# A change to a kernel

A Trainium2 kernel in raw Bass. Each change is traced through the code before it is run; then its result is given, and at the end why.

## The inputs

From the reference program:

~~~python
D_MODEL = 1024
BATCH = 1
SEQ = 512
DEPTH = 1
GRID_W = 64
CTX_LEN = 256
N_DIR = 2
N_MOD = 6
NORM_EPS = 1e-6
RWKV_HEAD = 64
RWKV_HEADS = 8
D_RWKV = RWKV_HEADS * RWKV_HEAD
LORA_W = 64
LORA_A = 64
LORA_G = 128
RWKV_COLS = 3 * D_RWKV + LORA_W + LORA_A + LORA_G
GN_EPS = 64e-5
MLSTM_HEADS = 4
MLSTM_DQK = 64
MLSTM_DV = 128
D_MLSTM_QK = MLSTM_HEADS * MLSTM_DQK
D_MLSTM = MLSTM_HEADS * MLSTM_DV
MLSTM_CHUNK = 64
IN_SIZES = (RWKV_COLS, 2 * D_MLSTM_QK, D_MLSTM, N_DIR * MLSTM_HEADS, N_DIR * MLSTM_HEADS, D_MLSTM, D_MODEL, D_MODEL)
IN_COLS = RWKV_COLS + 2 * D_MLSTM_QK + 2 * D_MLSTM + 2 * N_DIR * MLSTM_HEADS + 2 * D_MODEL
PEER_HEADS = 8
N_KEYS = 128
N_EXPERTS = N_KEYS * N_KEYS
PEER_TOPK = 16
PEER_QDIM = 256
KEY_DIM = PEER_QDIM // 2
PEER_BLOCK = 128
kernel_name = "hybrid_rwkv7_mlstm_peer_dit_layer"
~~~

The reference program's inputs, by name, type and shape:

~~~text
x: float32 [1, 512, 1024]
c: float32 [1, 1024]
ctx: float32 [1, 256, 1024]
c_ctx: float32 [1024]
ada_w: float32 [1, 1024, 6144]
ada_b: float32 [1, 6144]
norm1_g: float32 [1, 1024]
w_in: float32 [1, 1024, 5392]
rwkv_conv: float32 [1, 3, 1792]
rwkv_w0: float32 [1, 2, 512]
rwkv_w_up: float32 [1, 2, 64, 512]
rwkv_a0: float32 [1, 2, 512]
rwkv_a_up: float32 [1, 2, 64, 512]
rwkv_g_up: float32 [1, 128, 512]
rwkv_k_k: float32 [1, 512]
rwkv_k_a: float32 [1, 512]
rwkv_r_k: float32 [1, 512]
rwkv_ln_w: float32 [1, 512]
rwkv_ln_b: float32 [1, 512]
mlstm_conv: float32 [1, 3, 512]
mlstm_i_b: float32 [1, 2, 4]
mlstm_f_b: float32 [1, 2, 4]
mlstm_norm_g: float32 [1, 512]
w_branch_a: float32 [1, 512, 1024]
w_branch_b: float32 [1, 512, 1024]
w_out: float32 [1, 1024, 1024]
norm2_g: float32 [1, 1024]
peer_wq: float32 [1, 1024, 2048]
peer_keys: float32 [1, 8, 2, 128, 128]
peer_u: float32 [1, 16384, 1024]
peer_v: float32 [1, 16384, 1024]
final_g: float32 [1024]
~~~

## The kernel

This version passes the check below. Parts that the changes do not touch are left out, as marked.

~~~python
from contextlib import ExitStack
import numpy as np
import concourse.bass as bass
from concourse import mybir
F32 = mybir.dt.float32
F32R = mybir.dt.float32r
U32 = mybir.dt.uint32
ALU = mybir.AluOpType
ACT = mybir.ActivationFunctionType
AX = mybir.AxisListType
P = 128
D = 1024
KT = D // P
TX, TC = 512, 256
GRID_W = 64
ROWS = TX // GRID_W
N_MOD = 6
# ... lines 18 to 21 left out
PAIRS = 4
C = 64
GN_EPS = 64e-5
DECAY = float(np.exp(-0.5))
MH = 4
DQK, DV = 64, 128
MC = 128
GROWS = 36
QK_TILES = 4
PH, NK, TOPK = 8, 128, 16
class Count:
    def __init__(self, eng, sem):
        self.eng, self.sem, self.n = eng, sem, 0
# ... lines 35 to 39 left out
    def __init__(self, sem, names):
        self.sem, self.names = sem, list(names)
# ... lines 42 to 54 left out
    def __init__(self):
        self.used = []
    def semaphore(self, nc, name):
        s = nc.alloc_semaphore(name)
        self.used.append(s)
        return s
# ... lines 61 to 64 left out
def alloc(nc, ctx, side="left"):
    def sb(name, shape, dt=F32):
        return ctx.enter_context(nc.sbuf_tensor(name, shape, dt, side=side))
    return sb
# ... lines 69 to 76 left out
def phase_front(nc, a, b, h_dram, block):
    with ExitStack() as ctx:
        sb = alloc(nc, ctx)
        def sem(name):
            return b.semaphore(nc, name)
        def psum(name, shape):
            return ctx.enter_context(nc.psum_tensor(name, shape, F32))
# ... lines 84 to 86 left out
        bias = sb("ada_bias", [P, N_MOD * KT])
        scale = sb("scale1", [P, 2, KT])
# ... lines 89 to 105 left out
        sq = flat_v[:, 0:4 * (TX + TC)].rearrange("p (s n t) -> p s n t", s=2, n=2)
# ... lines 107 to 116 left out
        sq_done, paired, sum_mm, root_done = sem("fr_sq"), sem("fr_paired"), sem("fr_sum"), sem("fr_root")
        ada_mm, row_out, turned_mm = sem("fr_ada_mm"), sem("fr_row_out"), sem("fr_turned")
        scaled, h_hi, h_lo, h_done = sem("fr_scaled"), sem("fr_h_hi"), sem("fr_h_lo"), sem("fr_h_done")
# ... lines 120 to 199 left out
        def _(act):
# ... lines 201 to 247 left out
            with act.Fori(0, n_r) as i:
                for k in range(2):
                    act.wait_ge(mm_done[k], i + 1)
                    t = i * 2 + k
                    act.activation(b.fX[:, bass.ds(t, 1), :], ps_x[:, k].unsqueeze(1), ACT.Copy,
                                   scale=cw[:, bass.ds(t, 1), 1]).then_inc(centre[k], 1)
                    act.activation(b.fC[:, bass.ds(t, 1), :], ps_c[k][:, 0:TC].unsqueeze(1), ACT.Copy,
                                   scale=cw[:, bass.ds(t, 1), 1]).then_inc(centre[k], 1)
                    round_weights(i + 1, k)
            for i in range(n_q):
                for k in range(2):
                    act.wait_ge(mm_done[k], n_r + i + 1)
                    t = 2 * i + k
                    act.activation(b.qX[:, t, :].rearrange("p (w r) -> p r w", r=ROWS),
                                   ps_x[:, k].rearrange("p (r w) -> p r w", w=GRID_W), ACT.Copy,
                                   scale=cq[:, t, 1:2]).then_inc(centre[k], 1)
# ... lines 264 to 326 left out
        def _(v):
# ... lines 328 to 413 left out
            v.tensor_tensor(b.mod[:, R_TILE * PER + PER:, 0], raw2[:], bias[:, R_TILE * PER + PER:], ALU.add).then_inc(b.front_end, 1)
HALF_DECAY = 0.5 * DECAY
LEVELS = [2, 4, 8, 16, 32]
M_NEG1_ST, M_STRICT, M_NEG_INCL, M_INCL, M_OFF = 0, 1, 2, 3, 4
N_MASKS = 4 + len(LEVELS)
def rwkv_masks():
    r = np.arange(C)
    out = np.zeros((C, 2, N_MASKS, C), np.float32)
    for z in range(2):
# ... lines 423 to 432 left out
        for n, size in enumerate(LEVELS):
            out[:, z, M_OFF + n] = 0.5 * (off(size) & t_s)
    return np.concatenate([out, out], 0)
class ScanEntry:
    def __init__(self, nc, b, tag, ginv):
        def sem(name):
            return b.semaphore(nc, name + tag)
        self.ginv = ginv
# ... lines 441 to 447 stand in the diff
        def sem(name):
            return b.semaphore(nc, name + tag)
# ... lines 450 to 456 left out
        ps_n = [ctx.enter_context(nc.psum_tensor(f"ps_rn{k}" + tag, [P, 512], F32)) for k in range(PAIRS)]
# ... lines 458 to 460 left out
        sq_in, sq_done, norm_mm, norm_max, norm_root = (sem("rwf_kk"), sem("rwf_sq"), sem("rwf_norm"),
                                                        sem("rwf_max"), sem("rwf_sqrt"))
# ... lines 463 to 474 stand in the diff
                act.activation(th[:, n % 2], ps[2 * (n % 2)][:, 0:T], ACT.Tanh, bias=half[:, z, c:c + 1],
                               scale=0.5).then_inc(th_done, 1)
                act.activation(b.qa[:, z, c, 0:T], ps[2 * (n % 2) + 1][:, 0:T], ACT.Tanh,
                               bias=half[:, 2 + z, c:c + 1], scale=0.5).then_inc(a_done, 1)
# ... lines 479 to 481 left out
                act.activation(w65[:, c, :, 1:] if z == 0 else w65[:, c, :, 0:C],
                               th[:, n % 2].rearrange("p (n t) -> p n t", t=C), ACT.Exp,
                               bias=b.eps[:, 2:3], scale=-HALF_DECAY).then_inc(dec_done, 1)
                if z == 1:
                    act.wait_ge(a_done, n + 1)
                    act.activation(b.ke[:, z, c, 0:T], b.qa[:, z, c, 0:T], ACT.Identity, bias=ka[:, 1, c:c + 1],
                                   scale=ka[:, 0, c:c + 1]).then_inc(line_act, 1)
# ... lines 489 to 496 stand in the diff
                z, c = units[n]
                if n >= 2:
# ... lines 499 to 505 left out
                project(n)
            for c in range(PAIRS):
# ... lines 508 to 521 stand in the diff
            for c in range(PAIRS):
                v.tensor_scalar(b.kk[:, c, 0:T], f[:, 4 + c, :], vecs[:, 4, c:c + 1], None, ALU.mult).then_inc(sq_in, 1)
            v.tensor_scalar(half[:], vecs[:, 0:4, :], 0.5, None, ALU.mult)
# ... lines 525 to 538 left out
            def rates(n):
# ... lines 540 to 542 left out
                    v.wait_ge(line_pool, n + 1)
                else:
                    v.wait_ge(line_act, n - PAIRS + 1)
# ... lines 546 to 551 stand in the diff
            m.then_inc(norm_max, 1)
            v.wait_ge(slot_done, 1)
            for n in range(2):
# ... lines 555 to 561 left out
            v.wait_ge(scanned, PAIRS)
            v.memset(w65[:, :, :, C:C + 1], 0.0).then_inc(slot_done, 1)
# ... lines 564 to 569 stand in the diff
                return v.reciprocal(entry.ginv[g][:, c], b.G[:, g, c, o:o + C])
            for g in range(2):
                entry.gi_s[g].start(v)
            for n in range(PAIRS, 2 * PAIRS):
                decay(n)
                m = inverse(0, n - PAIRS)
# ... lines 576 to 581 stand in the diff
def phase_rwkv_scan(nc, a, b, f, T, tag, need_out, block, entry):
    nch = T // C
    with ExitStack() as ctx:
        sb = alloc(nc, ctx)
        def sem(name):
            return b.semaphore(nc, name + tag)
        def each(name, shape):
            return [sb(f"{name}{g}" + tag, shape) for g in range(2)]
# ... lines 590 to 599 stand in the diff
                                           if x + str(s) != f"Y{LEVELS[-1]}"] + ["R", "U"] + ["O"] * need_out + ["S"]
        prep_names = ["p"] + ["rho"] * need_out + ["kf", "q", "k"]
        copy_names = ["vs", "pd"] + ["ro"] * need_out
        dve_names = (["tt_m", "td"] + ["bt"] * need_out + ["mt"]
                     + ["at"] * need_out + [x + str(s) for s in LEVELS for x in ("ti", "td")
                                          if x + str(s) != f"ti{LEVELS[-1]}"] + ["s1", "s2"])
        act_names = ["lt", "qt", "kt", "ti", "v"] + [f"x{s}" for s in LEVELS] + ["r", "u"] + ["out"] * need_out
# ... lines 607 to 610 left out
        level_s = [Steps(sem(f"rws_level{g}"), [f"m{s}" for s in LEVELS]) for g in range(2)]
# ... lines 612 to 617 left out
        def mask(g, m, shape):
# ... lines 619 to 633 left out
        def _(g_):
            def prepare(n, g, first=False):
# ... lines 636 to 644 left out
                if first:
                    g_.wait_ge(entry.scanned, (g + 1) * PAIRS)
                    g_.wait_ge(entry.normed, (g + 1) * PAIRS)
                    g_.wait_ge(entry.line_act if g else entry.line_pool, PAIRS)
# ... lines 649 to 823 left out
        def _(v):
# ... lines 825 to 836 left out
            def body(i, more):
# ... lines 838 to 857 left out
                def turned(s, g):
# ... lines 859 to 883 left out
class MergeWeights:
    def __init__(self, nc, ctx, a, b):
        sb = alloc(nc, ctx, "right")
        self.a = a
        self.h = sb("mg_h", [P, KT, TX])
        self.raw = sb("mg_raw", [P, 2, KT, P])
        self.wh, self.wl = sb("mg_w_hi", [P, 2, KT, P], F32R), sb("mg_w_lo", [P, 2, KT, P], F32R)
        self.sg = sb("mg_sg", [P, 4, TX])
        self.raw_in = [b.semaphore(nc, f"mg_raw{k}") for k in range(2)]
        self.w_hi, self.w_lo, self.w_mm, self.o_tanh, self.ya_done = (
            b.semaphore(nc, f"mg_{n}") for n in ("w_hi_done", "w_lo_done", "w_mm", "o_tanh", "ya"))
# ... lines 895 to 902 left out
def phase_rwkv_output(nc, a, b, h_dram, mg, block):
    f = b.fX
    with ExitStack() as ctx:
        sb = alloc(nc, ctx)
        def sem(name):
            return b.semaphore(nc, name)
        g_up = sb("g_up", [P, D_RWKV])
        vecs = b.rwo_vecs
        sq = sb("rwo_sq", [P, 2, PAIRS, TX])
# ... lines 912 to 915 left out
        bonus_in, mean_mm, centred, squared = sem("rwo_bonus_in"), sem("rwo_mean"), sem("rwo_centred"), sem("rwo_squared")
        var_mm, rooted, inverse, gate_mm, evac, dve = (
# ... lines 918 to 1030 left out
COL_C, COL_W, COL_INTER, COL_FLOOR = 0, 1, 2, 3
F_ROW = 64
LN_MAX = 85.0
UNITS = 2 * MH
V_ORDER = [(TX + n * MC) // MC for n in range(TC // MC)] + list(range(TX // MC))
V_LATE = 2
def phase_values(nc, a, b, block):
    T = TX + TC
    NCH = T // MC
    with ExitStack() as ctx:
        sb = alloc(nc, ctx)
        def sem(name):
            return b.semaphore(nc, name)
# ... lines 1044 to 1046 left out
        bias = sb("gate_bias", [GROWS, 2])
# ... lines 1048 to 1054 left out
        ident = sb("gate_ident", [GROWS, GROWS])
# ... lines 1056 to 1059 left out
        v_in, small_in, next_in = sem("val_in"), sem("mlg_in"), sem("mls_in")
# ... lines 1061 to 1069 left out
        def _(sp):
# ... lines 1071 to 1074 left out
            sp.dma_start(bias[:], a["gate_bias"]).then_inc(small_in, 16)
            sp.dma_start(resets[:], a["gate_resets"]).then_inc(small_in, 16)
# ... lines 1077 to 1083 stand in the diff
            pe.wait_ge(b.front_const, 112)
            pe.wait_ge(b.front_h, KT)
# ... lines 1086 to 1088 left out
            for j in range(KT):
                mm = pe.matmul(ps_c[0:F_ROW + GROWS, 0:TC], wg[:, j, :], b.h[:, j, TX:],
# ... lines 1091 to 1106 left out
        def _(act):
            for k in range(2):
                act.wait_ge(b.front_taps[k], tiles + 1)
            act.activation(th[:], b.qX[:], ACT.Tanh, scale=0.5).then_inc(tanh_done, 1)
            act.wait_ge(dve, 3)
            act.activation(th[:, :, 0:TC], b.qC[:], ACT.Tanh, scale=0.5).then_inc(tanh_done, 1)
# ... lines 1113 to 1115 left out
            act.activation(bsum[:], bsum[:], ACT.Exp, scale=-1.0).then_inc(act_done, 1)
            act.wait_ge(act_done, 2)
            act.activation(bsum[:], bsum[:], ACT.Ln, bias=1.0).then_inc(act_done, 1)
            act.wait_ge(ones_col, 1)
            def evict(n):
                act.wait_ge(v_mm, n + 1)
                act.activation(b.vM[:, order[n], :, 0:DV], ps_v[n % 2][:].rearrange("p (h v) -> p h v", v=DV),
                               ACT.Copy).then_inc(v_out, 1)
# ... lines 1124 to 1126 left out
            act.activation(rows[:, 4], rows[:, 4], ACT.Exp).then_inc(act_done, 1)
            act.activation(rows[:, INTER], rows[:, INTER], ACT.Exp).then_inc(act_done, 1)
            act.activation(rows[:, FLOOR], rows[:, FLOOR], ACT.Exp, scale=-1.0).then_inc(act_done, 1)
# ... lines 1130 to 1132 left out
        def _(v):
            v.wait_ge(b.front_end, 1)
            v.memset(b.vM[:, :, :, DV:], 1.0).then_inc(ones_col, 1)
# ... lines 1136 to 1177 left out
            def in_time(dst, src, lo, hi):
                if lo == 0:
                    return v.tensor_copy(dst[lo:hi, :], src[lo:hi, :])
                v.tensor_copy(dst[lo:hi, 0:TC], src[lo:hi, 0:TC][:, ::-1]).then_inc(row_copy, 1)
# ... lines 1182 to 1187 left out
            v.tensor_copy(b.ends[:], rows[:, INTER, MC - 1:T:MC]).then_inc(row_copy, 1)
            v.tensor_copy(b.neg_m[0:32], rows[0:32, NEG_M, TC:T]).then_inc(row_copy, 1)
            v.tensor_copy(b.neg_m[32:GROWS], rows[32:GROWS, NEG_M, TC:T][:, ::-1]).then_inc(row_copy, 1)
            v.wait_ge(t_done, 1)
# ... lines 1192 to 1198 stand in the diff
    units += [(True, i, j, z) for i in range(n_x) for j in range(HP) for z in range(2)]
    last, first_x = len(units), n_c * HP * 2
    per = HP * 2
    W = DV + 1
    FRESH = 2 * W
    with ExitStack() as ctx:
# ... lines 1205 to 1226 stand in the diff
        ps_i = [ctx.enter_context(nc.psum_tensor(f"ps_mi{k}", [P, 512], F32)) for k in range(2)]
        zeroed, spread_done, ends_mm, kept = (sem(f"ml_{n}") for n in ("zero", "spread", "ends", "kept"))
# ... lines 1229 to 1239 stand in the diff
            return i if z == 0 else (n_x if latent else n_c) - 1 - i
        def outer(n):
            i, z = n // 2, n % 2
            return hc[:, z, i if z == 0 else n_x - 1 - i, :, 0:DV]
# ... lines 1244 to 1246 left out
        def _(g):
            g.memset(mC[:], 0.0).then_inc(zeroed, 1)
            g.wait_ge(zeroed, 1)
            blank = mC[32:LOW].rearrange("p u w -> p (u w)")[:, 0:TX]
# ... lines 1251 to 1265 stand in the diff
                for i in range(n_c):
                    mm = pe.transpose(ps_s[j][:, i * P:(i + 1) * P], b.qC[:, HP + j, i * MC:(i + 1) * MC], b.ident[:])
            mm.then_inc(kc_mm, 1)
            late = V_ORDER[len(V_ORDER) - V_LATE:]
            def late_value(n):
                for j in range(KT):
                    mm = pe.matmul(ps_u[n][:], b.h[:, j, late[n] * MC:(late[n] + 1) * MC], b.win_v[:, j, :],
# ... lines 1273 to 1292 left out
            def turned_keys(j):
                if j:
                    pe.wait_ge(exp_done, 4 * j * n_x)
# ... lines 1296 to 1298 left out
            def exponent(h, z):
# ... lines 1300 to 1305 left out
                elif n % 4 == 1:
                    pe.wait_ge(kx_done, n // 4 * 2 + 2)
                    if n > 1:
                        pe.wait_ge(exp_done, (n - 1) * n_x)
                else:
                    pe.wait_ge(exp_done, (n - 1) * n_x)
                wide = mask_r[:, z].unsqueeze(1).to_broadcast([P, n_x, MC])
                pe.matmul(out[:].rearrange("p (n t) -> p n t", t=MC), ident_r[:], wide, start=True, stop=False)
                pe.matmul(out[:], sel_r[:, z * MH + h, :], neg_r[:], start=False, stop=True).then_inc(e_mm, 1)
            def unit(n):
                latent, i, j, z = units[n]
                chunk = chunk_of(n)
# ... lines 1318 to 1345 left out
                for p in range(2):
                    lo = p * DQK
                    mm = pe.matmul(ps_u[k][lo:lo + DQK, FRESH:FRESH + W], kw[:, lo:lo + DQK], b.vM[:, v0, 2 * j + p, :],
                                   start=True, stop=True)
                mm.then_inc(unit_mm, 1)
            for h in range(MH):
# ... lines 1352 to 1354 left out
                for z in range(2):
                    exponent(h, z)
# ... lines 1357 to 1368 stand in the diff
                for z in range(2):
                    n = 2 * h + z
                    act.wait_ge(e_mm, n + 1)
                    for i in range(n_x):
                        t = slice(i * MC, (i + 1) * MC)
                        act.activation(pw[:, z, h, t], ps_e[(n + 1) % 2][:, t], ACT.Exp,
                                       bias=cols(COL_C, n_c + i, z, slice(h, h + 1))).then_inc(exp_done, 1)
            def inter(n):
                latent, i, j, z = units[n]
                chunk = chunk_of(n)
                act.wait_ge(unit_mm, n + 1)
                for p in range(2):
                    m = act.activation(hc[:, z, chunk, 2 * j + p], ps_i[p][:, 0:W], ACT.Copy,
                                       scale=cols(COL_INTER, n_c + chunk, z, slice(2 * j + p, 2 * j + p + 1)))
                m.then_inc(hi_done, 1)
            def squares(n):
                act.wait_ge(divided, n + 1)
                if n >= 2:
                    act.wait_ge(reduced, n - 1)
                act.activation(square[:, n % 2], outer(n), ACT.Square).then_inc(sq_done, 1)
            act.activation(ident_r[:], b.ident[:], ACT.Copy).then_inc(parts_act, 1)
            act.activation(mask_r[:], mask[:], ACT.Copy).then_inc(parts_act, 1)
            act.activation(sel_r[LOW:LOW + GROWS], select[:], ACT.Copy).then_inc(parts_act, 1)
            act.wait_ge(gaps, 2)
            act.activation(sel_r[0:GROWS], select[:], ACT.Copy).then_inc(parts_act, 1)
            for n in range(V_LATE):
                act.wait_ge(late_mm, n + 1)
                act.activation(b.vM[:, V_ORDER[n - V_LATE], :, 0:DV], ps_u[n][:].rearrange("p (h v) -> p h v", v=DV),
                               ACT.Copy).then_inc(late_out, 1)
            for h in range(MH):
                exponents(h)
            for i in range(n_x):
                for n in range(first_x + per * i, first_x + per * (i + 1)):
# ... lines 1402 to 1417 stand in the diff
            seld = select[:, :, 0].rearrange("r (z j p) -> r p j z", z=2, p=2)
            big = [GROWS, n_c + n_x, HP, 2]
            for p in range(2):
                v.tensor_tensor(spread[:, p].rearrange("r n (j z) -> r n j z", z=2),
                                b.ends[:].unsqueeze(2).unsqueeze(3).to_broadcast(big),
                                seld[:, p].unsqueeze(1).to_broadcast(big), ALU.mult).then_inc(spread_done, 1)
# ... lines 1424 to 1437 left out
            v.tensor_copy(keep[:].rearrange("p n u -> p (n u)"), ps_e[1][:, 0:(n_c + n_x) * per]).then_inc(kept, 1)
            v.wait_ge(kept, 1)
            v.wait_ge(zeroed, 1)
            def state(n):
# ... lines 1442 to 1446 left out
                v.scalar_tensor_tensor(out=mC[:, u], in0=mC[:, u],
                                       scalar=keep[:, i + (n_c if latent else 0), 2 * j + z:2 * j + z + 1],
                                       in1=ps_u[n % 2][:, FRESH:FRESH + W], op0=ALU.mult, op1=ALU.add).then_inc(c_done, 1)
            def keys(j):
                v.wait_ge(kx_mm, j + 1)
                for z in range(2):
                    v.tensor_tensor(
                        kw_x[:, z, j].rearrange("p n (e d) -> p n e d", d=DQK),
                        ps_e[0][:].rearrange("p (n e d) -> p n e d", e=2, d=DQK),
                        cols(COL_W, slice(n_c, n_c + n_x), z, slice(2 * j, 2 * j + 2)).unsqueeze(3).to_broadcast(
                            [P, n_x, 2, DQK]), ALU.mult).then_inc(kx_done, 1)
            def weigh(h, z):
                if z == 0:
                    v.wait_ge(score, h + 1)
                v.wait_ge(exp_done, (2 * h + z + 1) * n_x)
                v.tensor_tensor(pw[:, z, h], ps_s[h % 2][:], pw[:, z, h], ALU.mult).then_inc(p_done, 1)
# ... lines 1463 to 1468 left out
            def add(n):
                latent, i, j, z = units[n]
                chunk = chunk_of(n)
                v.wait_ge(hi_done, n - first_x + 1)
                v.tensor_tensor(hc[:, z, chunk, 2 * j:2 * j + 2], hc[:, z, chunk, 2 * j:2 * j + 2],
                                ps_u[n % 2][:, 0:2 * W].rearrange("p (e w) -> p e w", w=W), ALU.add).then_inc(sum_done, 1)
            def reduce(n):
                v.wait_ge(sq_done, n + 1)
                i, z = n // 2, n % 2
                v.tensor_reduce(ssq[:, z, i if z == 0 else n_x - 1 - i], square[:, n % 2], mybir.AxisListType.X,
                                ALU.add).then_inc(reduced, 1)
            for i in range(n_x):
# ... lines 1481 to 1483 left out
                if i:
                    for n in range(2 * (i - 1), 2 * i):
                        reduce(n)
                v.wait_ge(sum_done, per * (i + 1))
                for z in range(2):
                    chunk = i if z == 0 else n_x - 1 - i
                    den, d = hc[:, z, chunk, :, DV], dn[:, z, chunk]
# ... lines 1491 to 1510 stand in the diff
        self.q = sb("q_T", [P, 2, TX])
        self.ring = sb("wq_ring", [P, 2, KT, P])
        self.keys = b.acc[:, 0:4].rearrange("p a (h n) -> p (a h) n", n=NK)
        self.keys_in = b.semaphore(nc, "rt_keys")
        self.ring_in = [b.semaphore(nc, f"rt_ring{k}") for k in range(2)]
def phase_merge(nc, a, b, mg, first, block):
    with ExitStack() as ctx:
        sb = alloc(nc, ctx)
        def sem(name):
            return b.semaphore(nc, name)
# ... lines 1521 to 1524 left out
        sq = h2 = h
# ... lines 1526 to 1536 left out
        squared, sum_mm, rooted, dve, pair = sem("mg_sq"), sem("mg_sum"), sem("mg_root"), sem("mg_dve"), sem("mg_pair")
        added, scaled, h2_hi, h2_lo = sem("mg_added"), sem("mg_scaled"), sem("mg_h2_hi"), sem("mg_h2_lo")
# ... lines 1539 to 1562 left out
        def _(g):
# ... lines 1564 to 1566 left out
            for j in range(KT - 1):
                n = O_TILES + PART * KT + 2 + j
                mg.rest(g, n % 2, n)
                if j:
                    g.wait_ge(squared, j + 1)
                    if j > 1:
                        g.wait_ge(added, j - 1)
                    g.tensor_tensor(sq[:, 0], sq[:, 0], sq[:, j], ALU.add).then_inc(added, 1)
# ... lines 1575 to 1618 left out
        def _(act):
# ... lines 1620 to 1634 left out
            def square(j):
# ... lines 1636 to 1712 left out
TT = TX // P
LOW = -3.0e38
class Hidden:
    AHEAD = 4
    def __init__(self, nc, ctx, a, b, a_dram):
        sb = alloc(nc, ctx)
        self.a, self.b, self.dram = a, b, a_dram
        self.raw = sb("u_raw", [P, 2, KT * P])
        self.uh, self.ul = sb("u_hi", [P, 4, KT * P], F32R), sb("u_lo", [P, 4, KT * P], F32R)
        self.act = sb("act", [P, 2, TX])
        self.ps = [ctx.enter_context(nc.psum_tensor(f"ps_a{k}", [P, TX], F32)) for k in range(2)]
        self.raw_in = [nc.alloc_semaphore(f"hd_raw_in{k}") for k in range(2)]
        self.stored = [nc.alloc_semaphore(f"hd_stored{k}") for k in range(2)]
        self.w_stored = [nc.alloc_semaphore(f"w_stored{k}") for k in range(2)]
        self.hi, self.lo, self.mm, self.out = (nc.alloc_semaphore(f"hd_{n}") for n in ("hi", "lo", "mm", "out"))
    def load(self, sp, t, q, first=False):
# ... lines 1729 to 1755 left out
def phase_route(nc, a, b, hidden, first, block):
    with ExitStack() as ctx:
        sb = alloc(nc, ctx)
        def sem(name):
            return b.semaphore(nc, name)
# ... lines 1761 to 1763 left out
        S = b.acc[:, 4:8].rearrange("p (h k) (t n) -> p h k t n", h=2, n=NK)
# ... lines 1765 to 1782 left out
        ps_s = [ctx.enter_context(nc.psum_tensor(f"ps_sc{k}", [P, TT, NK], F32)) for k in range(2)]
# ... lines 1784 to 1797 left out
        sub_done, exp_done, soft, weight_done, turned, slots_out = (
# ... lines 1799 to 2065 left out
def phase_weights(nc, a, b, hidden, w_dram, block):
    SUB = 4
    S = 4
# ... lines 2069 to 2071 left out
    with ExitStack() as ctx:
        sb = alloc(nc, ctx)
        def sem(name):
            return b.semaphore(nc, name)
# ... lines 2076 to 2083 left out
        built, built_a, mm, evac = ([sem(f"w_{n}{k}") for k in range(S)] for n in ("built", "built_act", "mm", "evac"))
# ... lines 2085 to 2089 left out
        def bodies(eng, body, after=None):
# ... lines 2091 to 2165 left out
        def _(act):
            def measure(t, s):
                act.activation(away[:, s], iota, ACT.Abs, bias=b.slots[:, 3, bass.ds(t, 1)]).then_inc(dist, 1)
            def build(t, s, turn_):
                act.wait_ge(dist, turn_ * S + (s + 1))
                act.activation(oi[:, s, SUB - 2], away[:, s], ACT.Relu, bias=b.slots[:, 2, bass.ds(t, 1)],
                               scale=b.slots[:, 4, bass.ds(t, 1)]).then_inc(built_a[s], 1)
# ... lines 2173 to 2190 left out
def phase_experts(nc, a, b, hidden, w_dram, out, block):
    G = 4
    rounds = NK // G
    first_t = ROUTE_T + WEIGHT_T
    with ExitStack() as ctx:
        sb = alloc(nc, ctx)
        def sem(name):
            return b.semaphore(nc, name)
# ... lines 2199 to 2205 left out
        sq = v_raw[:].rearrange("p g (h t) -> p (g h) t", t=TX)
# ... lines 2207 to 2210 left out
        small_in, y_done, x_done, squared, added, summed, rooted, scaled, stored = (
# ... lines 2212 to 2297 left out
        def _(v):
# ... lines 2299 to 2315 left out
            for j in range(KT):
                v.scalar_tensor_tensor(out=b.acc[:, j], in0=b.x1[:, j], scalar=fg[:, j:j + 1], in1=rs[:],
                                       op0=ALU.mult, op1=ALU.mult).then_inc(scaled, 1)
        @block.tensor
        def _(pe):
# ... lines 2321 to 2350 left out
            pe.wait_ge(squared, KT)
            mm = pe.matmul(ps_y[0][:], b.ones[:], sq[:, KT - 1], start=False, stop=True)
            mm.then_inc(summed, 1)
def build_program(nc, a, out):
    with ExitStack() as ctx:
        sb = alloc(nc, ctx)
        b = Buffers()
        b.ones = sb("ones", [P, P])
        b.eps = sb("eps", [P, 4])
        b.ident = sb("ident", [P, P])
        b.mod = sb("mod", [P, N_MOD * KT, 2])
        b.silu_c = sb("silu_c", [P, KT, 2])
        b.acc = sb("mixed", [P, KT, TX])
        b.ya, b.yb = b.acc[:, 0:PAIRS], b.acc[:, PAIRS:]
        mixers = ExitStack()
# ... lines 2366 to 2368 left out
        const = ctx.enter_context(nc.semaphore("const_done"))
        with nc.Block() as block:
            @block.gpsimd
            def _(g):
                g.memset(b.ones[:], 1.0).then_inc(const, 1)
                g.memset(b.eps[:, 0:1], NORM_EPS).then_inc(const, 1)
                g.memset(b.eps[:, 1:2], GN_EPS).then_inc(const, 1)
                g.memset(b.eps[:, 2:3], -HALF_DECAY).then_inc(const, 1)
                g.wait_ge(const, 4)
        h_dram = nc.dram_tensor("h_scratch", [P, KT, TX], F32, kind="Internal").ap()
        with mixers:
            sm = alloc(nc, mixers)
            b.fX = sm("fX", [P, RW_TILES, TX])
            spent = ExitStack()
            b.fC = alloc(nc, spent, "right")("fC", [P, RW_TILES, TC])
# ... lines 2384 to 2389 stand in the diff
                b.qC = sl("qC", [P, QK_TILES, TC])
                b.vM = sl("vM", [P, (TX + TC) // MC, MH, DV + 1])
                b.ends = sl("gate_ends", [GROWS, (TX + TC) // MC])
                b.neg_m = sl("gate_neg_m", [GROWS, TX])
                b.g_cols = sl("g_cols", [P, 2, (TX + TC) // MC, 2, GROWS])
                with ExitStack() as norm:
                    b.h = alloc(nc, norm)("h_f32", [P, KT, TX + TC])
                    b.w_gates = alloc(nc, norm)("win_gates", [P, KT, F_ROW + GROWS])
                    with ExitStack() as parts:
                        sp_ = alloc(nc, parts)
                        b.hh, b.hl = sp_("h_hi", [P, KT, TX + TC], F32R), sp_("h_lo", [P, KT, TX + TC], F32R)
                        front_block = ExitStack()
                        block = front_block.enter_context(nc.Block())
                        phase_front(nc, a, b, h_dram, block)
# ... lines 2404 to 2414 stand in the diff
                b.ke = sr("ke", [P, 2, PAIRS, TX])
                b.kk = gone("kk", [P, PAIRS, TX])
                b.qa = gone("qa", [P, 2, PAIRS, TX])
                b.G = gone("G", [P, 2, PAIRS, TX // C * (C + 1)])
                b.state = gone("rw_state", [P, 2, PAIRS, C])
# ... lines 2420 to 2426 stand in the diff
                    phase_rwkv_features(nc, a, b, b.fX, TX, "_x", block, entry)
                    b.rwo = sr("rwo", [P, 2, PAIRS, TX])
                    phase_rwkv_scan(nc, a, b, b.fX, TX, "_x", True, block, entry)
                spent.close()
                b.clear_semaphores(nc)
                late = alloc(nc, ctx, "right")
# ... lines 2433 to 2440 left out
        a_dram = nc.dram_tensor("a_scratch", [NK, P, TX], F32, kind="Internal").ap()
# ... lines 2442 to 2461 left out
def turned(x):
    return x.T.reshape(-1, P, x.shape[0]).transpose(1, 0, 2)
def laid_out(x, c, ctx, c_ctx, ada_w, ada_b, norm1_g, w_in, rwkv_conv, rwkv_w0, rwkv_w_up, rwkv_a0,
# ... lines 2465 to 2472 left out
    for k, (w, bias) in enumerate(((w_i, mlstm_i_b[0]), (w_f, mlstm_f_b[0]))):
# ... lines 2474 to 2480 left out
    mask = np.zeros((P, 2, MC), np.float32)
# ... lines 2482 to 2486 left out
    select = np.zeros((GROWS, UNITS, P), np.float32)
# ... lines 2488 to 2530 left out
~~~

## The check

Each version is built for the chip and then run in the instruction-level simulator with its race detector on. The run must end, and the outputs must be finite and agree with the reference within bounds. A version can fail by a data race, a semaphore race, a deadlock, NaN or inf, wrong values, a read of memory that it has not written, or a refusal by the build. The simulator fills memory that was never written with NaN and refuses most reads of bytes that still belong to an earlier tile. The race detector takes semaphore waits and drains, with what follows from them, as order. Queue order serves between TensorE's matmuls and transposes, except in the row-tile case below; on another engine it does not order a compute instruction's write after an earlier compute instruction's read, whatever the distance. It also counts as data races, when nothing orders them, two engines on one PSUM bank and 32-partition quadrant, reads included; two matmuls from different row tiles of one tiling mode into one bank and quadrant; and two Pool instructions in which different Q7 cores both read or both write the same 16 partitions, the cores being counted from each operand's start partition. A wait on an engine's compute instruction covers its earlier compute instructions. Most reads of SBUF or PSUM bytes last written under another tensor's name are refused, padding included.

## Change 1, to the kernel above

~~~diff
--- before.py
+++ after.py
@@ -441,7 +441,7 @@
         self.gi_s = [Steps(sem(f"rws_gi{g}"), ["gi"]) for g in range(2)]
         self.scanned, self.normed = sem("rwf_scanned"), sem("rwf_normed")
         self.line_pool, self.line_act = sem("rwf_line_pool"), sem("rwf_line_act")
-def phase_rwkv_features(nc, a, b, f, T, tag, block, entry):
+def phase_rwkv_features(nc, a, b, f, T, tag, block, entry, end=None):
     nch = T // C
     with ExitStack() as ctx:
         sb = alloc(nc, ctx)
@@ -463,12 +463,25 @@
         dve, slot_done = sem("rwf_dve"), sem("rwf_slot")
         scanned, normed, line_pool, line_act = entry.scanned, entry.normed, entry.line_pool, entry.line_act
         units = [(z, c) for z in range(2) for c in range(PAIRS)]
+        n_x = TX // MC
+        if end is not None:
+            end.place(nc, b)
+            square = sb("me_square", [P, 2, MH, DV])
+            hc, y = end.hc, b.acc[:].rearrange("p (z n) t -> p z n t", z=2)
+            def chunk(z):
+                return 0 if z else n_x - 1
+            def outer(z):
+                return hc[:, z, chunk(z), :, 0:DV]
         @block.scalar
         def _(act):
             act.activation(f[0:64, 12, :], f[0:64, 12, :], ACT.Tanh).then_inc(tanh_wd, 1)
             for c in range(PAIRS):
                 act.wait_ge(sq_in, c + 1)
                 act.activation(tmp[:, c, :], b.kk[:, c, 0:T], ACT.Square).then_inc(sq_done, 1)
+            if end is not None:
+                for z in range(2):
+                    act.wait_ge(end.divided, z + 1)
+                    act.activation(square[:, z], outer(z), ACT.Square).then_inc(end.squared, 1)
             act.wait_ge(half_done, 1)
             for n, (z, c) in enumerate(units):
                 act.wait_ge(proj, n + 1)
@@ -489,8 +502,26 @@
                 if n == 1:
                     act.wait_ge(norm_max, 1)
                     act.activation(tmp[:], tmp[:], ACT.Ln).then_inc(norm_root, 1)
+                    if end is not None:
+                        act.wait_ge(end.reduced, 2)
+                        act.activation(end.ssq[:], end.ssq[:], ACT.Ln, bias=b.eps[:, 0:1], scale=1.0 / DV).then_inc(
+                            end.rooted, 1)
                     act.wait_ge(norm_root, 1)
                     act.activation(tmp[:], tmp[:], ACT.Exp, scale=-0.5).then_inc(norm_root, 1)
+                    if end is not None:
+                        act.wait_ge(end.rooted, 1)
+                        act.activation(end.ssq[:], end.ssq[:], ACT.Exp, scale=-0.5).then_inc(end.rooted, 1)
+                        act.wait_ge(end.rooted, 2)
+                        for i in range(n_x):
+                            for h in range(MH):
+                                m = act.activation(y[:, 0, i, h * DV:(h + 1) * DV], hc[:, 0, i, h, 0:DV], ACT.Copy,
+                                                   scale=end.ssq[:, 0, i, h:h + 1])
+                            m.then_inc(end.scaled0, 1)
+                if n == PAIRS and end is not None:
+                    act.wait_ge(end.turned, 1)
+                    for h in range(MH // 2, MH):
+                        act.activation(b.yb[:, h, :].rearrange("p (r w) -> p w r", w=GRID_W),
+                                       ps_n[h][:].rearrange("p (w r) -> p w r", r=ROWS), ACT.Copy, scale=end.gain[:, h:h + 1])
         @block.tensor
         def _(pe):
             def project(n):
@@ -508,14 +539,32 @@
                 pe.wait_ge(sq_done, c + 1)
                 pe.matmul(ps_n[c][:, 0:T], b.block_ones[:], tmp[:, c, :], start=True, stop=True).then_inc(norm_mm, 1)
             for n in range(2, len(units)):
+                if n == PAIRS and end is not None:
+                    pe.wait_ge(norm_max, 1)
+                    for i in range(n_x):
+                        pe.wait_ge(end.summed, i + 1)
+                        for h in range(MH):
+                            mm = pe.transpose(ps_n[h][:, i * MC:(i + 1) * MC], y[:, 0, i, h * DV:(h + 1) * DV], b.ident[:])
+                    mm.then_inc(end.turned, 1)
                 project(n)
         @block.gpsimd
         def _(g):
+            if end is not None:
+                for z in range(2):
+                    g.tensor_tensor(outer(z), outer(z), end.dn[:, z, chunk(z)].unsqueeze(2).to_broadcast([P, MH, DV]),
+                                    ALU.mult).then_inc(end.divided, 1)
             g.wait_ge(half_done, 1)
             for c in range(PAIRS):
                 g.wait_ge(a_done, c + 1)
                 g.tensor_scalar(b.ke[:, 0, c, 0:T], b.qa[:, 0, c, 0:T], ka[:, 0, c:c + 1], ka[:, 1, c:c + 1], ALU.mult,
                                 ALU.add).then_inc(line_pool, 1)
+                if c == 1 and end is not None:
+                    g.wait_ge(end.rooted, 2)
+                    g.wait_ge(end.divided, 2)
+                    for i in range(n_x):
+                        g.tensor_tensor(y[:, 1, i].rearrange("p (h v) -> p h v", v=DV), hc[:, 1, i, :, 0:DV],
+                                        end.ssq[:, 1, i].unsqueeze(2).to_broadcast([P, MH, DV]), ALU.mult).then_inc(
+                                            end.scaled1, 1)
         @block.vector
         def _(v):
             link = Count(v, dve)
@@ -546,6 +595,10 @@
                 qa = b.qa[:, z, c, 0:T]
                 v.scalar_tensor_tensor(out=qa, in0=qa, scalar=1.0, in1=b.kk[:, c, 0:T], op0=ALU.add,
                                        op1=ALU.mult).then_inc(normed, 1)
+            if end is not None:
+                for z in range(2):
+                    v.wait_ge(end.squared, z + 1)
+                    v.tensor_reduce(end.ssq[:, z, chunk(z)], square[:, z], AX.X, ALU.add).then_inc(end.reduced, 1)
             for c in range(PAIRS):
                 v.wait_ge(norm_mm, c + 1)
                 m = v.tensor_scalar(tmp[:, c, :], ps_n[c][:, 0:T], 1e-24, None, ALU.max)
@@ -564,6 +617,11 @@
             v.wait_ge(slot_done, 2)
             for n in range(2, PAIRS):
                 rates(n)
+            if end is not None:
+                for i in range(n_x):
+                    v.wait_ge(end.scaled0, i + 1)
+                    v.wait_ge(end.scaled1, i + 1)
+                    v.tensor_tensor(y[:, 0, i], y[:, 0, i], y[:, 1, i], ALU.add).then_inc(end.summed, 1)
             def inverse(g, c):
                 v.wait_ge(scanned, g * PAIRS + c + 1)
                 o = (1 - g) if g == 0 else (nch - 1) * (C + 1)
@@ -576,6 +634,12 @@
                 if n == 2 * PAIRS - 1:
                     entry.gi_s[0].mark(m)
                 rates(n)
+                if n == PAIRS and end is not None:
+                    v.wait_ge(end.turned, 1)
+                    for h in range(MH // 2):
+                        v.tensor_scalar(b.yb[:, h, :].rearrange("p (r w) -> p w r", w=GRID_W),
+                                        ps_n[h][:].rearrange("p (w r) -> p w r", r=ROWS), end.gain[:, h:h + 1], None,
+                                        ALU.mult)
                 m = inverse(1, n - PAIRS)
                 if n == 2 * PAIRS - 1:
                     entry.gi_s[1].mark(m)
@@ -590,10 +654,13 @@
         RW = (3 if need_out else 2) * C
         UN = RW - C
         lt, mt, qt, kt, ti, td, xd = (each(n, [P, PAIRS, C]) for n in ("lt", "mt", "qt", "kt", "ti", "td", "xd"))
-        at, bt, vv, rr, uu, tm = (each(n, [P, PAIRS, C]) for n in ("at", "bt", "vv", "rr", "uu", "tm"))
-        lm = each("lm", [P, len(LEVELS), PAIRS, C])
+        if need_out:
+            at, bt, vv, rr, uu, tm = (each(n, [P, PAIRS, C]) for n in ("at", "bt", "vv", "rr", "uu", "tm"))
         pd, qs, ks, vs, ro, st = (each(n, [P, PAIRS, C]) for n in ("pd", "qs", "ks", "vs", "ro", "st"))
         pr, ginv = each("pr", [P, PAIRS, RW]), entry.ginv
+        if not need_out:
+            at, bt, vv, rr, uu, tm = (each(n, [P, PAIRS, C]) for n in ("at", "bt", "vv", "rr", "uu", "tm"))
+        lm = each("lm", [P, len(LEVELS), PAIRS, C])
         psw = [[ctx.enter_context(nc.psum_tensor(f"ps_rs{g}{k}" + tag, [P, 2, 512], F32)) for k in range(2)]
                for g in range(2)]
         pe_names = ["Q", "K", "T", "V"] + [x + str(s) for s in LEVELS for x in ("X", "Y", "YT")
@@ -1077,7 +1144,7 @@
             sp.dma_start(ident[:], a["ident"][0:GROWS, 0:GROWS]).then_inc(small_in, 16)
             sp.dma_start(b.select[:], a["select"]).then_inc(next_in, 16)
             sp.dma_start(b.m_mask[:], a["m_mask"]).then_inc(next_in, 16)
-            sp.dma_start(b.mlstm_g[:], a["mlstm_g"]).then_inc(next_in, 16)
+            sp.dma_start(b.memory_end.gain[:], a["mlstm_g"]).then_inc(next_in, 16)
             sp.wait_ge(next_in, 48)
         @block.tensor
         def _(pe):
@@ -1192,7 +1259,19 @@
             for k in range(2):
                 v.tensor_copy(b.g_cols[:, k].rearrange("p n k r -> p (n k r)"),
                               ps_t[k][:, 0:NCH * 2 * GROWS]).then_inc(cols_done, 1)
-def phase_mlstm(nc, a, b):
+class MemoryEnd:
+    def __init__(self, nc, ctx, b):
+        sb = alloc(nc, ctx)
+        self.ssq = sb("ml_ssq", [P, 2, TX // MC, MH])
+        self.dn = sb("ml_dn", [P, 2, TX // MC, MH])
+        self.gain = sb("mlstm_g", [P, MH])
+        self.hc = None
+    def place(self, nc, b):
+        def sem(name):
+            return b.semaphore(nc, name)
+        self.divided, self.squared, self.reduced, self.rooted = (sem(f"me_{n}") for n in ("div", "sq", "red", "root"))
+        self.scaled0, self.scaled1, self.summed, self.turned = (sem(f"me_{n}") for n in ("sc0", "sc1", "sum", "turned"))
+def phase_mlstm(nc, a, b, end):
     n_c, n_x = TC // MC, TX // MC
     HP = MH // 2
     units = [(False, i, j, z) for i in range(n_c) for j in range(HP) for z in range(2)]
@@ -1205,22 +1284,20 @@
         sb = alloc(nc, ctx)
         def sem(name):
             return b.semaphore(nc, name)
-        select, mask, ng = b.select, b.m_mask, b.mlstm_g
+        select, mask = b.select, b.m_mask
         spread = sb("ml_spread", [GROWS, 2, n_c + n_x, per])
         keep = sb("ml_keep", [P, n_c + n_x, per])
         mC = sb("mC", [P, per, W])
         kw_c = sb("ml_kw_c", [P, 2, HP, n_c, P])
         kw_x = sb("ml_kw_x", [P, 2, HP, n_x, P])
+        hc = sb("ml_hc", [P, 2, n_x, MH, W])
         pw = sb("ml_pw", [P, 2, MH, TX])
-        hc = sb("ml_hc", [P, 2, n_x, MH, W])
-        dn = sb("ml_dn", [P, 2, n_x, MH])
-        ssq = sb("ml_ssq", [P, 2, n_x, MH])
+        end.hc, dn, ssq = hc, end.dn, end.ssq
         square = sb("ml_square", [P, 2, MH, DV])
         LOW = 64
         sel_r = sb("ml_select_r", [LOW + GROWS, UNITS, P], F32R)
         neg_r = sb("ml_neg_m_r", [LOW + GROWS, TX], F32R)
         mask_r, ident_r = sb("ml_mask_r", [P, 2, MC], F32R), sb("ml_ident_r", [P, P], F32R)
-        y = b.acc[:].rearrange("p (z n) t -> p z n t", z=2)
         ps_s = [ctx.enter_context(nc.psum_tensor(f"ps_ms{k}", [P, 512], F32)) for k in range(2)]
         ps_e = [ctx.enter_context(nc.psum_tensor(f"ps_me{k}", [P, 512], F32)) for k in range(2)]
         ps_u = [ctx.enter_context(nc.psum_tensor(f"ps_mu{k}", [P, 512], F32)) for k in range(2)]
@@ -1229,11 +1306,10 @@
         kc_mm, kc_done, kx_mm, kx_done = sem("ml_kc_mm"), sem("ml_kc"), sem("ml_kx_mm"), sem("ml_kx")
         score, e_mm, exp_done, p_done = sem("ml_score"), sem("ml_e"), sem("ml_exp"), sem("ml_p")
         unit_mm, hi_done, sum_done, c_done = sem("ml_unit"), sem("ml_hi"), sem("ml_hc"), sem("ml_c")
-        den_done, sq_done, rooted, dve = sem("ml_den"), sem("ml_sq"), sem("ml_root"), sem("ml_dve")
+        den_done, sq_done, dve = sem("ml_den"), sem("ml_sq"), sem("ml_dve")
         divided, reduced = sem("ml_divided"), sem("ml_reduced")
         gaps, parts_act, parts_dve = sem("ml_gaps"), sem("ml_parts_act"), sem("ml_parts_dve")
         late_mm, late_out = sem("ml_value_mm"), sem("ml_value_out")
-        scaled, summed, turned = sem("ml_scaled"), sem("ml_sum"), sem("ml_turned")
         block = ctx.enter_context(nc.Block())
         def chunk_of(n):
             latent, i, j, z = units[n]
@@ -1251,15 +1327,11 @@
             for u in range(0, UNITS, TX // P):
                 g.tensor_copy(sel_r[32:LOW, u:u + TX // P].rearrange("r u p -> r (u p)"), blank).then_inc(gaps, 1)
             g.tensor_copy(neg_r[32:LOW], blank).then_inc(gaps, 1)
-            for n in range(2 * n_x):
+            for n in range(2 * n_x - 2):
                 i, z = n // 2, n % 2
                 g.wait_ge(den_done, n + 1)
                 d = dn[:, z, i if z == 0 else n_x - 1 - i]
                 g.tensor_tensor(outer(n), outer(n), d.unsqueeze(2).to_broadcast([P, MH, DV]), ALU.mult).then_inc(divided, 1)
-            g.wait_ge(rooted, 2)
-            for n in range(n_x):
-                g.tensor_tensor(y[:, 1, n].rearrange("p (h v) -> p h v", v=DV), hc[:, 1, n, :, 0:DV],
-                                ssq[:, 1, n].unsqueeze(2).to_broadcast([P, MH, DV]), ALU.mult).then_inc(scaled, 1)
         @block.tensor
         def _(pe):
             for j in range(HP):
@@ -1357,12 +1429,6 @@
                     unit(2 * h + z)
             for n in range(first_x, last):
                 unit(n)
-            for n in range(n_x):
-                pe.wait_ge(summed, n + 1)
-                for h in range(MH):
-                    out = (ps_s + ps_e)[h]
-                    mm = pe.transpose(out[:, n * MC:(n + 1) * MC], y[:, 0, n, h * DV:(h + 1) * DV], b.ident[:])
-            mm.then_inc(turned, 1)
         @block.scalar
         def _(act):
             def exponents(h):
@@ -1402,16 +1468,6 @@
                     inter(n)
                     if i and (n - first_x) % per in (per // 2 - 1, per - 1):
                         squares(2 * (i - 1) + (n - first_x) % per // (per // 2))
-            for n in range(2 * n_x - 2, 2 * n_x):
-                squares(n)
-            act.wait_ge(reduced, 2 * n_x)
-            act.activation(ssq[:], ssq[:], ACT.Ln, bias=b.eps[:, 0:1], scale=1.0 / DV).then_inc(rooted, 1)
-            act.wait_ge(rooted, 1)
-            act.activation(ssq[:], ssq[:], ACT.Exp, scale=-0.5).then_inc(rooted, 1)
-            act.wait_ge(turned, 1)
-            for h in range(MH // 2, MH):
-                act.activation(b.yb[:, h, :].rearrange("p (r w) -> p w r", w=GRID_W),
-                               (ps_s + ps_e)[h][:].rearrange("p (w r) -> p w r", r=ROWS), ACT.Copy, scale=ng[:, h:h + 1])
         @block.vector
         def _(v):
             link = Count(v, dve)
@@ -1491,20 +1547,6 @@
                     link(v.scalar_tensor_tensor(out=d, in0=den, scalar=-1.0, in1=den, op0=ALU.mult, op1=ALU.max))
                     link(v.tensor_tensor(d, d, cols(COL_FLOOR, n_c + chunk, z, slice(0, MH)), ALU.max))
                     v.reciprocal(d, d).then_inc(den_done, 1)
-            for n in range(2 * n_x - 2, 2 * n_x):
-                reduce(n)
-            v.wait_ge(rooted, 2)
-            for n in range(n_x):
-                y0 = y[:, 0, n].rearrange("p (h v) -> p h v", v=DV)
-                link(v.tensor_tensor(y0, hc[:, 0, n, :, 0:DV], ssq[:, 0, n].unsqueeze(2).to_broadcast([P, MH, DV]),
-                                     ALU.mult))
-                v.wait_ge(scaled, n + 1)
-                v.tensor_tensor(y[:, 0, n], y[:, 0, n], y[:, 1, n], ALU.add).then_inc(summed, 1)
-            v.wait_ge(turned, 1)
-            for h in range(MH // 2):
-                v.tensor_scalar(b.yb[:, h, :].rearrange("p (r w) -> p w r", w=GRID_W),
-                                (ps_s + ps_e)[h][:].rearrange("p (w r) -> p w r", r=ROWS), ng[:, h:h + 1], None,
-                                ALU.mult).then_inc(dve, 1)
 class FirstQuery:
     def __init__(self, nc, ctx, b):
         sb = alloc(nc, ctx)
@@ -2384,6 +2426,7 @@
             b.wa_up = sm("wa_up", [P, 2, D_RWKV])
             b.rw_vecs = sm("rw_vecs", [P, 6, PAIRS])
             b.rwo_vecs = sm("rwo_vecs", [P, 3, PAIRS])
+            b.memory_end = MemoryEnd(nc, mixers, b)
             with ExitStack() as ml:
                 sl = alloc(nc, ml)
                 b.qX = sl("qX", [P, QK_TILES, TX])
@@ -2404,11 +2447,10 @@
                     later = alloc(nc, ml, "right")
                     b.select = later("select", [GROWS, UNITS, P])
                     b.m_mask = later("m_mask", [P, 2, MC])
-                    b.mlstm_g = later("mlstm_g", [P, MH])
                     b.win_v = later("win_v", [P, KT, MH * DV])
                     with front_block:
                         phase_values(nc, a, b, block)
-                    phase_mlstm(nc, a, b)
+                    phase_mlstm(nc, a, b, b.memory_end)
             b.clear_semaphores(nc)
             with ExitStack() as rw:
                 sr, gone = alloc(nc, rw), alloc(nc, spent, "right")
@@ -2420,7 +2462,7 @@
                 ginv = [sr(f"ginv{g}", [P, PAIRS, C]) for g in range(2)]
                 with nc.Block() as block:
                     entry = ScanEntry(nc, b, "_c", ginv)
-                    phase_rwkv_features(nc, a, b, b.fC, TC, "_c", block, entry)
+                    phase_rwkv_features(nc, a, b, b.fC, TC, "_c", block, entry, b.memory_end)
                     phase_rwkv_scan(nc, a, b, b.fC, TC, "_c", False, block, entry)
                 with nc.Block() as block:
                     entry = ScanEntry(nc, b, "_x", ginv)
~~~

### Trace

1. The hunks in order.
- `phase_rwkv_features` gains `end`; `end.place` makes eight semaphores, `me_square` is allocated, and `hc` and `y` (a view of `b.acc`) are named.
- Scalar: two Squares before `half_done`; at `n == 1` Ln and Exp of `ssq` and sixteen scaled copies into `y[:, 0]`; at `n == PAIRS` two copies from `ps_n[2..3]` to `yb`.
- Tensor: sixteen transposes into `ps_n` before `project(4)`.
- Pool: two multiplies into `hc` first, four into `y[:, 1]` at `c == 1`.
- Vector: two reduces, four sums, two PSUM reads of `ps_n[0..1]`.
- Scan: `at..tm` and `lm` are allocated after `pr` when `need_out` is false.
- `gain`, `dn` and `ssq` move to `MemoryEnd`; `hc` goes before `pw`.
- `phase_mlstm` loses its tail; `build_program` wires this up.

2. Does phase_mlstm still close without its tail? Pool now runs `range(2 * n_x - 2)`, n = 0..5, so `divided` reaches 6. `squares` is called for i = 1..3 with 2*(i-1)+0 or 1, so n = 0..5; the last waits `divided` 6 and `reduced` 4. Vector's `reduce` runs over the same n = 0..5. `den_done` still reaches 8, so `dn` is complete. The removed waits on `rooted`, `scaled`, `summed` and `turned` go together with their increments. No waiter is left behind.

3. Which chunks are unfinished? n = 6 is i = 3, z = 0, chunk 3; n = 7 is z = 1, chunk 0. `return 0 if z else n_x - 1` gives the same two. Every entry of `ssq` is therefore written before the Ln over `end.ssq[:]`: six by the earlier phase, two by the new reduces, with `act.wait_ge(end.reduced, 2)` between.

4. `hc` is read after its stack is closed. Do other tensors take its bytes? Offsets counted from after `memory_end`: qX 8192, qC 4096, vM 12384, ends 24, neg_m 2048, g_cols 3456, h 24576, w_gates 3200 make 57976. Then spread 192, keep 96, mC 2064, kw_c 4096 and kw_x 8192 put `hc` at 72616; its 16512 bytes end at 89128. Padding could only raise these.

5. What the rw stack puts there: ke 16384 and two ginv of 1024 make 18432. Features at T = 256 add about 10 KB by the shapes used (tmp 4096, th 2048, w65 4160, small ones), then `me_square` 4096; the allocation lines are partly left out, but nearly 40 KB more would be needed to reach 72616. The scan starts at 18432: 14 buffers of 1024, 12 of pd..st, pr 4096, 12 of at..tm, lm 10240. The sum is 18432 + 14336 + 12288 + 4096 + 12288 + 10240 = 71680, below 72616.

6. From the right: fC 14336, kk 8192, qa 16384, G 16640 and state 2048 make 57600. With `hc` the two sides need 89128 + 57600 = 146728 above the common base. In phase_mlstm the left reaches 89128 + 28160 (pw, square, sel_r, neg_r, mask_r, ident_r) and the right holds 14336 + 21504, 153128 in all. That peak is essentially unchanged by the move, and it fitted before. The right side therefore stays above `hc`, which keeps its bytes under its own name.

7. Can `me_square` be overwritten early by scan buffers of the same block? Its last readers are the two reduces. Scalar waits `reduced` 2. Pool waits `rooted` 2, which follows from it. Vector waits `scaled0`, which also follows. Each possible writer is ordered after the reads.

8. Data order for `y`. Pool's first products need only `hc` and `dn`, from the earlier block. Scalar waits `divided` z+1 and then squares. The scaled copies wait `rooted` 2; `scaled0` sits on the last head and covers the earlier three. Pool waits `rooted` 2 and its own `divided` 2 before `y[:, 1]`. Vector's sum i waits `scaled0` and `scaled1` at i+1. `yb` is `acc[:, 4:]`, the bytes of `y[:, 1]`: are they overwritten before the sums read them? Both writers wait `turned`, and the transposes waited `summed` up to 4. Those reads are over.

9. Is `y[:, 0]`, `acc[:, 0:4]`, otherwise in use in this block? No printed line of the features or the scan names `b.acc` or `b.ya` there. Left-out lines could; none shown does.

10. PSUM. `ps_n[c]` is read by Vector's max; `m.then_inc(norm_max, 1)` is on the last of four and covers the others, and Tensor waits `norm_max` before transposing. Heads 0 and 1 are read by Vector, 2 and 3 by Scalar, each `psum_tensor` of 512 fp32 being one bank; the Trainium skill has a collision only on a shared bank and quadrant. `turned` is on the last transpose, and matmuls complete in program order.

11. The reads into `yb` carry no increment. Can the scan's `psw`, which takes all eight banks, be written under them? Pool's `prepare` for g = 1 waits `entry.scanned` 8, whose later increments come from `decay(5..7)` on Vector, after the read at n = 4, and `line_act` 4, from Scalar's n = 7, after its read. A wait on an engine's compute instruction covers its earlier compute instructions. For g = 0 the gate is `scanned` 4, which could be too early alone. Scalar's reads precede its evacuation of unit 5, but the wait inside `project` is left out. `gi_s[0]` is marked at n = 7, after Vector's read. The `psw[0]` pair would also lie over `ps` rather than `ps_n` if `ps` is allocated first; that line is left out. The g = 0 case is likely closed, not wholly shown.

12. Deadlock? Scalar n = 0: no new wait. At n = 1 it waits `norm_max`, which Vector gives after its reduces; those need only `squared`, issued before `half_done`. Pool at c = 1 waits `rooted` 2 from Scalar n = 1, whose `a_done` 2 came earlier in that iteration. `line_pool` 2 precedes the new Pool block, so `rates(0..1)` are not held; `line_pool` 3 follows it and needs nothing from Vector's sums. The sums come after `rates(3)`, which needs units 2 and 3, already projected before the transposes. Tensor waits `summed` 4 and then gives `turned`; Scalar n = 4 needs `proj` 5 after that. Vector's n = 4 wait on `turned` is already met. No cycle.

13. Semaphores. Each of the eight has one incrementing engine, and `place` runs after `b.clear_semaphores(nc)`. Names with `me_` clash with none printed. For `_x`, `end` is None, so `place` runs once.

14. Operand legality. Pool touches only SBUF. The Vector `tensor_scalar` has one PSUM input and a `[P, 1]` scalar. Scalar's scales are `[P, 1]` slices of `ssq` and `gain`. `gain` is loaded under the name `mlstm_g` with `next_in` 48 waited. The loops inserted in Scalar use i, h and m and leave n, z and c alone; Pool's uses i only.

15. Weighing. No fault is certain. The riskiest access is the read of `hc` after its stack closes; the arithmetic ending at 71680 against 72616 closes it. The remainder is the g = 0 bank reuse and possible hidden users of `b.acc`. The forecast is a pass.

Verdict before the run: it passes the check (chance of passing: 77 in 100).

### Result

The version passed the check.

## Why change 1 passed

A near version failed with a data race:

~~~text
RaceCondition: Single-core race (core 0)
READ(ml_hc) without proper synchronization with prior op WRITE(G) which is DVE instruction #310, but this READ is only synchronized with DVE instructions through #309.
Prior Instruction I-2009 : DVE TensorScalarPtr wait:S[rwf_decay_c]>=1 out=[dt.float32@G_set:[[4160, 128], [1, 260]]] in=[dt.float32@w65_c_set:[[1040, 128], [1, 260]], 0, dt.float32@w65_first_c_set:[[260, 128], [1, 260]]] op0=AluOpType.mult reverse0=False op1=AluOpType.add reverse1=False apply_transpose=False is_tensor_scalar_addr=False is_scalar_tensor_tensor=True is_tensor_tensor_scan=True negate_second_output=False  update:S[rwf_scanned_c]++1
[cut]
~~~

From that version to this one:

~~~diff
--- before.py
+++ after.py
@@ -1291,6 +1291,6 @@
         kw_c = sb("ml_kw_c", [P, 2, HP, n_c, P])
         kw_x = sb("ml_kw_x", [P, 2, HP, n_x, P])
+        hc = sb("ml_hc", [P, 2, n_x, MH, W])
         pw = sb("ml_pw", [P, 2, MH, TX])
-        hc = sb("ml_hc", [P, 2, n_x, MH, W])
         end.hc, dn, ssq = hc, end.dn, end.ssq
         square = sb("ml_square", [P, 2, MH, DV])
~~~

The risk is that `ml_hc` is now read after `phase_mlstm` has released it, while later tensors are placed by the same two-sided allocation. The line `hc = sb("ml_hc", ...)` standing before `pw` keeps it safe.

Counted from the end of `memory_end`, `hc` then spans 72616 to 89128 bytes. The right side holds 57600 bytes (`fC`, `kk`, `qa`, `G`, `rw_state`). Together that is 146728, under the 153128 that `phase_mlstm` itself needs, so the right side stays clear. On the left the printed scan buffers end at 71680.

The near version put `hc` after the 16384 bytes of `pw`, so it ended at 105512. With 57600 that is 163112, which is 9984 over the same peak, so the peak no longer guarantees room. The message confirms the overlap: `READ(ml_hc)` against `WRITE(G)`, a Vector instruction that increments `rwf_scanned_c`. Only the order of the two allocations differs. The reader is not named; it is likely one of the new products from `hc` into `y`.

The rule comes from the message and the check: a read of bytes that another engine has written needs proper synchronization with that write, by waits and drains or what follows from them.

The trace in hindsight. The forecast was right. Step 6 decided it: recounted, 57600, 146728 and 153128 all hold, and they put the right side clear of `hc`. Step 14 is wrong that the loops inserted in Scalar leave `z` alone and that Pool's use `i` only: the two Squares and Pool's first two products each stand under `for z in range(2)`. That is harmless, since Pool's loop comes before its old loop, and Scalar's loop over `units` sets `z` anew. Step 15 credits only "The arithmetic ending at 71680 against 72616"; that bounds the left side, whereas the near run broke on the right, at `G`, so step 6 belonged beside it. Steps 9 and 11 rested on left-out lines (other users of `b.acc`, the waits before the scan writes `psw`), and step 5 estimated part of the features' space. The pass settles these doubts for the simulator only; on the chip they are not run.

To carry over. When a buffer is read after its allocation scope has closed, add up the bytes of later tensors from both the left and the right side, and check that its position among its neighbours keeps it clear of each one whose writes are not ordered after its reads.
